# A change to a kernel

A Trainium2 kernel in Tile for eight cores. Each change is traced through the code before it is run; then its result is given, and at the end why.

## The inputs

From the reference program:

~~~python
D_MODEL = 1024
BATCH = 1
SEQ = 512
DEPTH = 1
ATTN_HEADS = 8
ATTN_HEAD_DIM = 64
ATTN_WIDTH = ATTN_HEADS * ATTN_HEAD_DIM
GMLP_GROUPS = 8
GMLP_GROUP_DIM = 64
GMLP_WIDTH = GMLP_GROUPS * GMLP_GROUP_DIM
MIX_WIDTH = ATTN_WIDTH + GMLP_WIDTH
IN_COLS = 3 * ATTN_WIDTH + 2 * GMLP_WIDTH
Q_BLOCK = 128
GMLP_CHUNK = 128
PEER_HEADS = 8
PEER_N_KEYS = 128
PEER_N_EXPERTS = PEER_N_KEYS * PEER_N_KEYS
PEER_QUERY_DIM = 256
PEER_HALF = PEER_QUERY_DIM // 2
PEER_TOPK = 16
PEER_TOKEN_BLOCK = 128
PLE_DIM = 256
LN_EPS = 1e-5
DEEPNORM_ALPHA = (2.0 * DEPTH) ** 0.25
DEEPNORM_BETA = (8.0 * DEPTH) ** -0.25
kernel_name = "hybrid_sb_attn_gmlp_peer_deepnorm"
_drawn_inputs = setup_float32
def setup_float32(seed: int = 0) -> dict:
    key = jax.random.key(0)
    ks = jax.random.split(key, 24)
    f32 = jnp.float32
    n = lambda k, shape, s: jax.random.normal(k, shape, f32) * s
    L = DEPTH
    return {
        "x": n(ks[0], (BATCH, SEQ, D_MODEL), 1.0),
        "p": n(ks[1], (DEPTH, BATCH, SEQ, PLE_DIM), 1.0),
        "w_in": n(ks[2], (L, D_MODEL, IN_COLS), D_MODEL ** -0.5),
        "attn_out_g": 1.0 + n(ks[3], (L, ATTN_WIDTH), 0.05),
        "gmlp_vn_g": 1.0 + n(ks[4], (L, GMLP_WIDTH), 0.05),
        "gmlp_vn_b": n(ks[5], (L, GMLP_WIDTH), 0.02),
        "gmlp_ws": n(ks[6], (L, GMLP_GROUPS, GMLP_CHUNK, GMLP_CHUNK), GMLP_CHUNK ** -0.5),
        "gmlp_bs": 1.0 + n(ks[7], (L, GMLP_GROUPS, GMLP_CHUNK), 0.1),
        "gmlp_out_g": 1.0 + n(ks[8], (L, GMLP_WIDTH), 0.05),
        "w_out": n(ks[9], (L, MIX_WIDTH, D_MODEL), MIX_WIDTH ** -0.5 * DEEPNORM_BETA),
        "ln1_g": 1.0 + n(ks[10], (L, D_MODEL), 0.05),
        "ln1_b": n(ks[11], (L, D_MODEL), 0.02),
        "peer_wq": n(ks[12], (L, D_MODEL, PEER_HEADS * PEER_QUERY_DIM), D_MODEL ** -0.5),
        "peer_subkeys": n(ks[13], (L, PEER_HEADS, 2, PEER_N_KEYS, PEER_HALF), PEER_HALF ** -0.5),
        "peer_u": n(ks[14], (L, PEER_N_EXPERTS, D_MODEL), D_MODEL ** -0.5),
        "peer_v": n(ks[15], (L, PEER_N_EXPERTS, D_MODEL), DEEPNORM_BETA),
        "ln2_g": 1.0 + n(ks[16], (L, D_MODEL), 0.05),
        "ln2_b": n(ks[17], (L, D_MODEL), 0.02),
        "ple_wproj": n(ks[18], (L, PLE_DIM, D_MODEL), PLE_DIM ** -0.5 * DEEPNORM_BETA),
        "ple_wgate": n(ks[19], (L, D_MODEL, D_MODEL), D_MODEL ** -0.5),
        "ple_bgate": n(ks[20], (L, D_MODEL), 0.02),
        "ln3_g": 1.0 + n(ks[21], (L, D_MODEL), 0.05),
        "ln3_b": n(ks[22], (L, D_MODEL), 0.02),
    }
def setup_float32(seed=0):
    import zlib
    import numpy as np
    out = dict(_drawn_inputs(seed))
    spreads = {}
    factors = {'gmlp_vn_b': 3.793, 'ln2_b': 2.969, 'ple_bgate': 29.207, 'ln3_b': 2.835}
    for name, (base, spread) in spreads.items():
        noise = np.random.default_rng([zlib.crc32(name.encode()), seed]).standard_normal(out[name].shape)
        drawn = base * np.exp(spread * noise) if base else spread * noise
        out[name] = __import__('jax').numpy.asarray(drawn.astype(out[name].dtype))
    for name, factor in factors.items():
        out[name] = (out[name] * factor).astype(out[name].dtype)
    return out
def setup_inputs():
    return {k: jnp.asarray(v).astype(jnp.bfloat16) for k, v in setup_float32(0).items()}
~~~

## The kernel

This version passes the check below. Lines that stand in the diff are not repeated here, as marked.

~~~python
from concourse import mybir
import concourse.bass as bass
BF = mybir.dt.bfloat16
F32 = mybir.dt.float32
F16 = mybir.dt.float16
I32 = mybir.dt.int32
ALU = mybir.AluOpType
ACT = mybir.ActivationFunctionType
RG = [list(range(8))]
CORES = ("core_a", "core_b", "hbm")
ALPHA = 2.0 ** 0.25
# ... lines 12 to 18 stand in the diff
        "gmlp_ws": (None, CORES, None, None),
        "gmlp_bs": (None, CORES, None),
        "peer_wq": (None, None, CORES),
        "peer_subkeys": (None, CORES, None, None, None),
        "peer_u": (None, CORES, None),
        "peer_v": (None, CORES, None),
    }
def kernel(tc, ins, outs):
    nc = tc.nc
# ... lines 28 to 34 stand in the diff
    def P(shape, dt, name, tag, bufs):
        return ps.tile(shape, dt, name=name, tag=tag, bufs=bufs)
    def Z(shape, name, dt=F32):
        return P(shape, dt, name, "z", 4)
    def M(shape, name, dt=F32):
        return P(shape, dt, name, "m", 2)
# ... lines 41 to 53 stand in the diff
    gb = T([40, 128], BF, "gb")
    for i, nm in enumerate(("ln1_g", "ln1_b", "ln2_g", "ln2_b")):
        dma(out=gb[i * 8:i * 8 + 8, :], in_=ins[nm][0].rearrange("(k p) -> k p", p=128))
    dma(out=gb[32:40, 0:64], in_=ins["attn_out_g"][0].rearrange("(k p) -> k p", p=64))
    dma(out=gb[32:40, 64:128], in_=ins["gmlp_out_g"][0].rearrange("(k p) -> k p", p=64))
    vng = T([128, 64], BF, "vng")
    vnb = T([128, 64], BF, "vnb")
    dma(out=vng[:], in_=ins["gmlp_vn_g"][0].partition_broadcast(128))
# ... lines 62 to 82 stand in the diff
            r = T([128, 512], BF, "r_" + nm, tag=tag)
# ... lines 84 to 101 stand in the diff
    ntri = T([128, 128], F16, "ntri")
    nc.gpsimd.memset(ntri[:], -1.0)
    nc.gpsimd.affine_select(out=ntri[:], in_=ntri[:], compare_op=ALU.is_ge, fill=0.0, base=0, pattern=[[-1, 128]], channel_multiplier=1)
    none_ = T([128, 128], F16, "none_")
    nc.gpsimd.memset(none_[:], -1.0)
# ... lines 107 to 152 stand in the diff
        nc.vector.tensor_mul(wT[:], pws[:], wmask[:])
        pgb = TP([128, 40], "pgb")
# ... lines 155 to 205 stand in the diff
        nc.vector.tensor_scalar(out=gmv[:], in0=gtot[:], scalar1=1.0 / 512, scalar2=None, op0=ALU.mult)
        gvar = T([128, 4], F32, "gvar")
        nc.vector.tensor_mul(gvar[:], gmv[:, :, 0], gmv[:, :, 0])
        nc.vector.tensor_sub(gvar[:], gmv[:, :, 1], gvar[:])
# ... lines 210 to 308 stand in the diff
        skT = T([128, 2, 128], BF, "skT")
        nc.vector.tensor_copy(skT[:], psk[:])
        wqT = T([128, 2, 8, 128], BF, "wqT", tag="oa0")
        for pp in range(2):
            pq = TP([128, 8, 128], "pq")
# ... lines 314 to 319 stand in the diff
            for kk in range(2):
# ... lines 321 to 333 stand in the diff
        wg3 = ins["ple_wgate"][0].rearrange("(k p) c -> p k c", p=128)
# ... lines 335 to 357 stand in the diff
        nc.vector.tensor_scalar(out=ia[:], in0=ti[:, :, 0, :], scalar1=127, scalar2=7, op0=ALU.bitwise_and, op1=ALU.logical_shift_left)
        nc.vector.tensor_scalar(out=ib[:], in0=ti[:, :, 1, :], scalar1=127, scalar2=None, op0=ALU.bitwise_and)
        mx = T([128, 4], F32, "mx")
        nc.vector.tensor_add(mx[:], top[:, :, 0, 0], top[:, :, 1, 0])
        v1 = T([128, 4, 16], F32, "v1")
        nc.vector.tensor_sub(v1[:], top[:, :, 0, :], mx[:].unsqueeze(2).to_broadcast([128, 4, 16]))
        groups = ((0, 1, 16), (1, 1, 8), (2, 2, 5), (4, 4, 3), (8, 8, 1))
        NC_ = 54
        cand = T([128, 4, NC_], F32, "cand")
        code = T([128, 4, NC_], I32, "code")
        o = 0
        for i0, ni, nj in groups:
            for dst, s1, s2, op in ((cand, v1[:], top[:, :, 1, :], ALU.add), (code, ia[:], ib[:], ALU.bitwise_or)):
                nc.vector.tensor_tensor(
                    out=dst[:, :, o:o + ni * nj].rearrange("p h (i j) -> p h i j", i=ni),
                    in0=s1[:, :, i0:i0 + ni].unsqueeze(3).to_broadcast([128, 4, ni, nj]),
                    in1=s2[:, :, 0:nj].unsqueeze(2).to_broadcast([128, 4, ni, nj]), op=op)
# ... lines 375 to 386 stand in the diff
        key = msk
        nc.vector.scalar_tensor_tensor(
# ... lines 389 to 399 stand in the diff
        nc.vector.tensor_scalar(out=abi[:, :, 1, :], in0=ki, scalar1=127, scalar2=None, op0=ALU.bitwise_and)
        graw = T([128, 4, 16], F32, "graw")
        nc.vector.tensor_scalar(out=graw[:].bitcast(I32), in0=ki, scalar1=-16384, scalar2=None, op0=ALU.bitwise_and)
        gz = T([128, 4], F32, "gz")
        nc.vector.tensor_reduce(out=gz[:], in_=graw[:], axis=mybir.AxisListType.X, op=ALU.add)
        nc.vector.reciprocal(gz[:], gz[:])
        keys = T([64, 4, 2, 3, 16], F16, "keys")
        for u in range(2):
# ... lines 408 to 432 stand in the diff
            def bc(v):
                return kT3[:, v, tt * 16:tt * 16 + 16].unsqueeze(1).to_broadcast([128, 128, 16])
            nc.vector.tensor_tensor(out=oa[:], in0=iorep[:], in1=bc(0), op=ALU.is_equal)
            nc.vector.tensor_tensor(out=ob[:], in0=iorep[:], in1=bc(1), op=ALU.is_equal)
# ... lines 437 to 450 stand in the diff
                    nc.tensor.matmul(pf[dh][:], at[:, a].rearrange("p r t -> p (r t)"), vw[a // 8][:, a % 8, dh * 512:dh * 512 + 512], start=a == 0, stop=a == 15)
# ... lines 452 to 458 stand in the diff
        y2 = T([128, 512], F32, "y2", tag="yy")
# ... lines 460 to 468 stand in the diff
        nc.vector.tensor_add(x2n[:], x2n[:], rows["ln2_b"][:])
        pgt = Z([128, 512], "pgt")
        for dh in range(2):
# ... lines 472 to 480 stand in the diff
        nc.vector.scalar_tensor_tensor(out=y3[:], in0=x2n[:], scalar=ALPHA, in1=tg[:], op0=ALU.mult, op1=ALU.add, accum_out=st3[:, 0:1])
        mv3, rs3 = layer_norm_stats(y3, st3, "3")
# ... lines 483 to 493 stand in the diff
~~~

## The check

Each version is built for the chip and then run in the instruction-level simulator with its race detector on. The run must end, and the outputs must be finite and agree with the reference within bounds. A version can fail by a data race, a semaphore race, a deadlock, NaN or inf, wrong values, a read of memory that it has not written, or a refusal by the build. The simulator fills memory that was never written with NaN and refuses most reads of bytes that still belong to an earlier tile. Tile gives a tile its slot at its first write; tiles of one tag take their slots in the order in which the code first writes them, while other ready work may be reordered; a deadlock over slots is found when the kernel is built.

## Change 1, to the kernel above

~~~diff
--- before.py
+++ after.py
@@ -12,7 +12,6 @@
 EPS = 1e-5
 def input_shard_spec():
     return {
-        "x": (None, CORES, None),
         "p": (None, None, CORES, None),
         "gmlp_vn_g": (None, CORES),
         "gmlp_vn_b": (None, CORES),
@@ -28,7 +27,8 @@
     out = outs[0]
     pid = nc.sync.partition_id()
     with tc.tile_pool(name="sb", bufs=1) as sb, tc.psum_pool(name="ps", bufs=1) as ps:
-        _body(tc, nc, ins, out, pid, sb, ps)
+        with tc.manual_schedule():
+            _body(tc, nc, ins, out, pid, sb, ps)
 def _body(tc, nc, ins, out, pid, sb, ps):
     def T(shape, dt, name, **kw):
         return sb.tile(shape, dt, name=name, **kw)
@@ -41,13 +41,19 @@
     def TP(shape, name, dt=BF):
         return P(shape, dt, name, "tp", 2)
     dma = nc.sync.dma_start
-    x_nat = T([128, 512], BF, "x_nat")
+    from concourse.masks import make_identity
+    idb = T([128, 128], BF, "idb")
+    make_identity(nc, idb[:])
+    warm = T([128, 512], BF, "warm", tag="e1")
+    nc.vector.memset(warm[:], 0.0)
+    nc.scalar.preload_act_table(ACT.Gelu)
+    xf = T([128, 4, 1024], BF, "xf", tag="Fr")
     xs = ins["x"][0]
-    for dh in range(2):
-        dma(out=x_nat[dh * 64:dh * 64 + 64, :], in_=xs[:, dh * 512:dh * 512 + 512])
+    for tt in range(4):
+        dma(out=xf[:, tt, :], in_=xs[tt * 128:tt * 128 + 128, :])
     win = T([128, 8, 8, 64], BF, "win", tag="or")
     w3 = ins["w_in"][0].rearrange("(k p) c -> p k c", p=128)
-    for slot, seg in ((0, 0), (1, 3), (2, 1), (3, 2), (4, 4)):
+    for slot, seg in ((4, 4), (3, 2), (1, 3), (0, 0), (2, 1)):
         dma(out=win[:, :, slot, :], in_=w3[:, :, bass.ds(pid * 64 + seg * 512, 64)])
     wsn = T([128, 128], BF, "wsn")
     dma(out=wsn[:], in_=ins["gmlp_ws"][0, 0])
@@ -62,21 +68,26 @@
     dma(out=vnb[:], in_=ins["gmlp_vn_b"][0].partition_broadcast(128))
     bsr = T([1, 128], BF, "bsr")
     dma(out=bsr[:], in_=ins["gmlp_bs"][0])
-    wor = T([128, 8, 1024], BF, "wor", tag="wor")
-    wo2 = ins["w_out"][0].rearrange("(g s d) c -> g d s c", g=2, s=8)
-    for s in range(0, 8, 2):
-        for g in range(2):
-            dma(out=wor[g * 64:g * 64 + 64, s:s + 2, :], in_=wo2[g, :, s:s + 2, :])
+    x_nat = T([128, 512], BF, "x_nat")
+    for dh in range(2):
+        dma(out=x_nat[dh * 64:dh * 64 + 64, :], in_=xs[bass.ds(pid * 64, 64), dh * 512:dh * 512 + 512])
     skn = T([128, 2, 128], BF, "skn")
     dma(out=skn[:], in_=ins["peer_subkeys"][0, 0].rearrange("p n k -> n p k"))
     wqn = T([128, 8, 256], BF, "wqn", tag="oa1")
     wq3 = ins["peer_wq"][0].rearrange("(k p) c -> p k c", p=128)
-    for s in range(0, 8, 4):
-        dma(out=wqn[:, s:s + 4, :], in_=wq3[:, s:s + 4, :])
+    for k in range(0, 8, 4):
+        dma(out=wqn[:, k:k + 4, :], in_=wq3[:, k:k + 4, :])
+    wor = T([128, 8, 1024], BF, "wor", tag="wor")
+    wo2 = ins["w_out"][0].rearrange("(g s d) c -> g d s c", g=2, s=8)
+    for k in range(0, 8, 2):
+        for g in range(2):
+            dma(out=wor[g * 64:g * 64 + 64, k:k + 2, :], in_=wo2[g, :, k:k + 2, :])
     un = [T([128, 8, 1024], BF, f"un{i}") for i in range(2)]
+    vw = [T([128, 8, 1024], BF, f"vw{i}") for i in range(2)]
     u3 = ins["peer_u"][0].rearrange("(a b) d -> b a d", b=128)
-    for a in range(16):
-        dma(out=un[a // 8][:, a % 8, :], in_=u3[:, a, :])
+    v3 = ins["peer_v"][0].rearrange("(a b) d -> b a d", b=128)
+    for a in range(8):
+        dma(out=un[0][:, a, :], in_=u3[:, a, :])
     rows = {}
     def load_rows(names):
         for nm, tag in names:
@@ -84,18 +95,6 @@
             for dh in range(2):
                 dma(out=r[dh * 64:dh * 64 + 64, :], in_=ins[nm][0, dh * 512:dh * 512 + 512].partition_broadcast(64))
             rows[nm] = r
-    load_rows((("ln1_g", "rg"), ("ln1_b", "rb")))
-    bgr = T([1, 1024], BF, "bgr")
-    dma(out=bgr[:], in_=ins["ple_bgate"][:, :])
-    pn = T([64, 256], BF, "pn")
-    dma(out=pn[:], in_=ins["p"][0, 0])
-    wpj = T([128, 2, 1024], BF, "wpj", tag="ga", bufs=2)
-    dma(out=wpj[:], in_=ins["ple_wproj"][0].rearrange("(k p) c -> p k c", p=128))
-    from concourse.masks import make_identity
-    idb = T([128, 128], BF, "idb")
-    make_identity(nc, idb[:])
-    idh = T([128, 128], F16, "idh")
-    nc.vector.tensor_copy(idh[:], idb[:])
     zneg = T([128, 128], BF, "zneg")
     nc.gpsimd.memset(zneg[:], 0.0)
     nc.gpsimd.affine_select(out=zneg[:], in_=zneg[:], compare_op=ALU.is_gt, fill=-30000.0, base=0, pattern=[[1, 128]], channel_multiplier=-1)
@@ -107,46 +106,82 @@
     wmask = T([128, 128], BF, "wmask")
     nc.gpsimd.memset(wmask[:], 1.0)
     nc.gpsimd.affine_select(out=wmask[:], in_=wmask[:], compare_op=ALU.is_ge, fill=0.0, base=0, pattern=[[1, 128]], channel_multiplier=-1)
-    pairm = T([128, 128], F32, "pairm")
-    for h in range(2):
-        sl = slice(h * 64, h * 64 + 64)
-        for c in range(2):
-            nc.vector.tensor_scalar(out=pairm[sl, c * 64:c * 64 + 64], in0=idb[sl, sl], scalar1=1.0 / 1024, scalar2=None, op0=ALU.mult)
-    sel = T([128, 2], BF, "sel")
-    nc.gpsimd.memset(sel[:], 0.0)
-    nc.gpsimd.memset(sel[0:64, 0:1], 1.0 / 512)
-    nc.gpsimd.memset(sel[64:128, 1:2], 1.0 / 512)
+    onesel = T([128, 1], BF, "onesel")
+    nc.gpsimd.memset(onesel[:], 1.0 / 512)
     ones1 = T([1, 64], BF, "ones1")
     nc.gpsimd.memset(ones1[:], 1.0)
     epst = T([128, 1], F32, "epst")
     nc.gpsimd.memset(epst[:], EPS)
     iotn = T([128, 128], I32, "iotn")
     nc.gpsimd.iota(iotn[:], [[1, 128]], base=0, channel_multiplier=0)
-    iorep = T([128, 128, 16], F16, "iorep")
+    iorep = T([128, 128, 16], F16, "iorep", tag="iorep")
     nc.gpsimd.iota(iorep[:], [[1, 128], [0, 16]], base=0, channel_multiplier=0, allow_small_or_imprecise_dtypes=True)
-    warm = T([128, 512], BF, "warm", tag="e1")
-    nc.vector.memset(warm[:], 0.0)
-    xT = [T([128, 8, 4, 64], BF, f"xT{i}", tag=f"gr{i}") for i in range(2)]
+    idh = T([128, 128], F16, "idh")
+    nc.vector.tensor_copy(idh[:], idb[:])
+    pairm = T([128, 128], F32, "pairm")
+    for h in range(2):
+        sl = slice(h * 64, h * 64 + 64)
+        for c in range(2):
+            nc.vector.tensor_scalar(out=pairm[sl, c * 64:c * 64 + 64], in0=idb[sl, sl], scalar1=1.0 / 1024, scalar2=None, op0=ALU.mult)
     stall = T([128, 8, 8], F32, "stall")
-    mixr = T([128, 8, 64], F16, "mixr")
+    mixg = T([128, 8, 64], F16, "mixg")
+    mixa = T([128, 8, 64], F16, "mixa")
     x1A = [T([128, 8, 4, 64], F16, f"x1A{i}") for i in range(2)]
     keyr = T([64, 8, 48], F16, "keyr")
-    with tc.collective(replica_groups=RG, shared_outs=[t[:] for t in xT + [stall, mixr] + x1A + [keyr]], sems=7) as cc:
+    with tc.collective(replica_groups=RG, shared_outs=[t[:] for t in [stall, mixg, mixa] + x1A + [keyr]], sems=6) as cc:
         sems = list(cc.sems)
         def send(dst, src, **kw):
             s = sems.pop(0)
             inc = cc.remote_dma_broadcast_einops(dst, src, remote_sem=s, **kw)
-            cc.wait_inc(s, inc, acquire=[dst])
-        pxt = TP([128, 4, 2, 64], "pxt")
-        for c in range(4):
-            nc.tensor.transpose(pxt[:, c], x_nat[:, c * 128:c * 128 + 128], idb[:])
-        xl = T([128, 2, 4, 64], BF, "xl", tag="xl")
-        for dh in range(2):
-            (nc.vector.tensor_copy if dh == 0 else nc.scalar.copy)(xl[:, dh], pxt[:, :, dh, :])
-            send(xT[dh][:], xl[:, dh], repeat="R p c t -> S p R c t")
+            return lambda: cc.wait_inc(s, inc, acquire=[dst])
         pw = M([128, 512], "pw")
-        for i in range(10):
+        for i in range(6):
             nc.tensor.matmul(pw[:], warm[:, 0:128], warm[:], start=True, stop=True)
+        xT = [T([128, 4, 512], BF, f"xT{i}", tag=f"gr{i}") for i in range(2)]
+        for tt in range(4):
+            px = Z([128, 8, 128], f"px{tt}", BF)
+            for k in range(8):
+                nc.tensor.transpose(px[:, k], xf[:, tt, k * 128:k * 128 + 128], idb[:])
+            for i in range(2):
+                eng = nc.vector.tensor_copy if (tt + i) % 2 == 0 else nc.scalar.copy
+                eng(xT[i][:, :, tt * 128:tt * 128 + 128], px[:, i * 4:i * 4 + 4])
+        psV = M([128, 4, 128], "psV")
+        for tt in range(4):
+            for k in range(8):
+                nc.tensor.matmul(psV[:, tt, :], xT[k // 4][:, k % 4, tt * 128:tt * 128 + 128], win[:, k, 3:5, :], start=k == 0, stop=k == 7)
+        psA = Z([128, 512], "psA")
+        psB = Z([64, 512], "psB")
+        for k in range(8):
+            nc.tensor.matmul(psA[:], win[:, k, 0:2, :], xT[k // 4][:, k % 4, :], start=k == 0, stop=k == 7)
+        for k in range(8):
+            nc.tensor.matmul(psB[:], win[:, k, 2, :], xT[k // 4][:, k % 4, :], start=k == 0, stop=k == 7)
+        gv = T([128, 4, 64], F16, "gv")
+        nc.scalar.activation(gv[:], psV[:, :, 64:128], ACT.Gelu)
+        vh = T([128, 4, 64], F16, "vh")
+        nc.vector.tensor_copy(vh[:], psV[:, :, 0:64])
+        gst = T([128, 4, 2], F32, "gst")
+        gsq = T([128, 4, 64], F32, "gsq", tag="e0")
+        nc.vector.tensor_mul(gsq[:], gv[:], gv[:])
+        nc.vector.tensor_reduce(out=gst[:, :, 0], in_=gv[:], axis=mybir.AxisListType.X, op=ALU.add)
+        nc.vector.tensor_reduce(out=gst[:, :, 1], in_=gsq[:], axis=mybir.AxisListType.X, op=ALU.add)
+        rstall = send(stall[:], gst[:].rearrange("p a b -> p (a b)"), repeat="R p f -> S p R f")
+        gu = T([128, 512], F16, "gu", tag="fs2")
+        nc.scalar.activation(gu[64:128, :], psA[64:128, :], ACT.Gelu)
+        qT = T([128, 512], F16, "qT", tag="fs0")
+        kT = T([128, 512], F16, "kT", tag="fs1")
+        nc.vector.tensor_scalar(out=qT[0:64], in0=psA[0:64, :], scalar1=0.125, scalar2=None, op0=ALU.mult)
+        nc.scalar.preload_act_table(ACT.Softplus)
+        nc.vector.tensor_copy(kT[0:64], psB[:])
+        zt = [None] * 4
+        sp = T([128, 4, 512], F16, "sp", tag="gr2")
+        for j in (3, 2, 1, 0):
+            w = 512 - 128 * j
+            z = Z([128, w], f"z{j}")
+            nc.tensor.matmul(z[:], kT[0:64, j * 128:j * 128 + 128], qT[0:64, j * 128:], start=True, stop=False, skip_group_check=True)
+            nc.tensor.matmul(z[:, 0:128], idb[:], zneg[:], start=False, stop=True, skip_group_check=True)
+            zt[j] = z
+            nc.scalar.activation(sp[:, j, 0:w], z[:], ACT.Softplus)
+        nc.scalar.preload_act_table_set("natural_log_exp_and_others")
         pws = TP([128, 128], "pws")
         nc.tensor.transpose(pws[:], wsn[:], idb[:])
         wT = T([128, 128], BF, "wT")
@@ -155,51 +190,9 @@
         nc.tensor.transpose(pgb[:], gb[:], idb[0:40, 0:40])
         gbT = T([128, 40], F32, "gbT")
         nc.vector.tensor_copy(gbT[:], pgb[:])
-        def xk(k):
-            return xT[k // 4][:, :, k % 4, :]
-        psA = Z([128, 512], "psA")
-        psB = Z([64, 512], "psB")
-        for k in range(8):
-            nc.tensor.matmul(psA[:], win[:, k, 0:2, :], xk(k), start=k == 0, stop=k == 7)
-            nc.tensor.matmul(psB[:], win[:, k, 2, :], xk(k), start=k == 0, stop=k == 7)
-        psV = M([128, 4, 128], "psV")
-        for tt in range(4):
-            for k in range(8):
-                for u in range(2):
-                    nc.tensor.matmul(psV[u * 64:u * 64 + 64, tt, :], xT[k // 4][:, 2 * tt + u, k % 4, :], win[:, k, 3:5, :], start=k == 0, stop=k == 7)
-        qT = T([128, 512], F16, "qT", tag="fs0")
-        kT = T([128, 512], F16, "kT", tag="fs1")
-        nc.vector.tensor_scalar(out=qT[0:64], in0=psA[0:64, :], scalar1=0.125, scalar2=None, op0=ALU.mult)
-        nc.scalar.copy(kT[0:64], psB[:])
-        vh = T([128, 4, 64], F16, "vh")
-        nc.vector.tensor_copy(vh[:], psV[:, :, 0:64])
-        gv = T([128, 4, 64], F16, "gv")
-        nc.scalar.activation(gv[:], psV[:, :, 64:128], ACT.Gelu)
-        gu = T([128, 512], F16, "gu", tag="fs2")
-        nc.scalar.activation(gu[64:128, :], psA[64:128, :], ACT.Gelu)
-        zt = []
-        for j in range(4):
-            w = 512 - 128 * j
-            z = Z([128, w], f"z{j}")
-            nc.tensor.matmul(z[:], kT[0:64, j * 128:j * 128 + 128], qT[0:64, j * 128:], start=True, stop=False, skip_group_check=True)
-            nc.tensor.matmul(z[:, 0:128], idb[:], zneg[:], start=False, stop=True, skip_group_check=True)
-            zt.append(z)
-        sp = T([128, 4, 512], F16, "sp", tag="gr2")
-        for j in (3, 2, 1, 0):
-            w = 512 - 128 * j
-            nc.scalar.activation(sp[:, j, 0:w], zt[j][:], ACT.Softplus)
-        gst = T([128, 4, 2], F32, "gst")
-        gsq = T([128, 4, 64], F32, "gsq", tag="e0")
-        nc.vector.tensor_mul(gsq[:], gv[:], gv[:])
-        nc.vector.tensor_reduce(out=gst[:, :, 0], in_=gv[:], axis=mybir.AxisListType.X, op=ALU.add)
-        nc.vector.tensor_reduce(out=gst[:, :, 1], in_=gsq[:], axis=mybir.AxisListType.X, op=ALU.add)
-        send(stall[:], gst[:].rearrange("p a b -> p (a b)"), repeat="R p f -> S p R f")
-        for i in (3, 2, 1, 0):
-            for j in range(3, i - 1, -1):
-                w = 512 - 128 * j
-                off = (j - i) * 128
-                nc.tensor.matmul(zt[i][:, off:off + w], (ntri if i == j else none_)[:], sp[:, j, 0:w], start=False, stop=j == i, skip_group_check=True)
-        nc.scalar.preload_act_table_set("natural_log_exp_and_others")
+        ax = T([128, 512], F32, "ax", tag="tg")
+        nc.vector.tensor_scalar(out=ax[:], in0=x_nat[:], scalar1=ALPHA, scalar2=None, op0=ALU.mult)
+        rstall()
         gtot = T([128, 4, 2], F32, "gtot")
         nc.vector.tensor_reduce(out=gtot[:].rearrange("p a b -> p (a b)"), in_=stall[:].rearrange("p r f -> p f r"), axis=mybir.AxisListType.X, op=ALU.add)
         gmv = T([128, 4, 2], F32, "gmv")
@@ -210,99 +203,36 @@
         grs = T([128, 4], F32, "grs")
         nc.scalar.activation(grs[:], gvar[:], ACT.Ln, bias=epst[:])
         nc.scalar.activation(grs[:], grs[:], ACT.Exp, scale=-0.5)
-        aT = T([128, 4, 512], F16, "aT", tag="gr3")
-        for i in (0, 1, 2, 3):
-            w = 512 - 128 * i
-            nc.scalar.activation(aT[:, i, 0:w], zt[i][:], ACT.Exp)
-        psO = M([64, 512], "psO")
-        for i in range(4):
-            w = 512 - 128 * i
-            nc.tensor.matmul(psO[:, i * 128:], vh[:, i, :], aT[:, i, 0:w], start=i == 0, stop=i == 3, skip_group_check=True)
         vln = T([128, 4, 64], F32, "vln", tag="e0")
         for c in range(4):
             nc.vector.tensor_scalar(out=vln[:, c, :], in0=gv[:, c, :], scalar1=gmv[:, c, 0:1], scalar2=grs[:, c:c + 1], op0=ALU.subtract, op1=ALU.mult)
         nc.vector.tensor_mul(vln[:], vln[:], vng[:].unsqueeze(1).to_broadcast([128, 4, 64]))
         vlh = T([128, 4, 64], F16, "vlh")
         nc.vector.tensor_add(vlh[:], vln[:], vnb[:].unsqueeze(1).to_broadcast([128, 4, 64]))
+        aT = T([128, 4, 512], F16, "aT", tag="gr3")
+        psO = M([64, 512], "psO")
+        nc.tensor.matmul(psO[:], warm[:, 0:64], warm[:], start=True, stop=False, skip_group_check=True)
+        for i in (3, 2, 1, 0):
+            w = 512 - 128 * i
+            for j in range(3, i - 1, -1):
+                wj = 512 - 128 * j
+                off = (j - i) * 128
+                nc.tensor.matmul(zt[i][:, off:off + wj], (ntri if i == j else none_)[:], sp[:, j, 0:wj], start=False, stop=j == i, skip_group_check=True)
+            nc.scalar.activation(aT[:, i, 0:w], zt[i][:], ACT.Exp)
         psG = M([128, 512], "psG")
         for c in range(4):
             nc.tensor.matmul(psG[64:128, c * 128:c * 128 + 128], vlh[:, c, :], wT[:], start=True, stop=False, skip_group_check=True)
             nc.tensor.matmul(psG[64:128, c * 128:c * 128 + 128], ones1[:], bsr[:], start=False, stop=True, skip_group_check=True)
         mixT = T([128, 512], F16, "mixT", tag="fs3")
         nc.vector.tensor_mul(mixT[64:128, :], gu[64:128, :], psG[64:128, :])
-        nc.scalar.copy(mixT[0:64, :], psO[:])
-        send(mixr[:], mixT[:], rearrange="R p (S t) -> S p R t")
-        wos = T([128, 8, 1024], F16, "wos", tag="gh")
-        for s in range(8):
-            nc.vector.tensor_scalar(out=wos[:, s, :], in0=wor[:, s, :], scalar1=gbT[:, 32 + s:33 + s], scalar2=None, op0=ALU.mult)
-        msq = T([128, 8, 64], BF, "msq", tag="e1")
-        nc.vector.tensor_mul(msq[:], mixr[:], mixr[:])
-        psS = M([128, 2], "psS")
-        for s in range(8):
-            for dh in range(2):
-                nc.tensor.matmul(psS[dh * 64:dh * 64 + 64, :], msq[:, s, :], sel[:], start=s == 0, stop=s == 7)
-        psPa = Z([128, 512], "psPa")
-        psPg = Z([128, 512], "psPg")
-        for s in range(8):
-            for dh in range(2):
-                for g, pp in ((0, psPa), (1, psPg)):
-                    nc.tensor.matmul(pp[dh * 64:dh * 64 + 64, :], mixr[g * 64:g * 64 + 64, s, :], wos[g * 64:g * 64 + 64, s, dh * 512:dh * 512 + 512], start=s == 0, stop=s == 7)
-        rms = T([128, 2], F32, "rms")
-        nc.scalar.activation(rms[:], psS[:], ACT.Ln, bias=epst[:])
-        nc.scalar.activation(rms[:], rms[:], ACT.Exp, scale=-0.5)
-        def layer_norm_stats(y, st, nm):
-            sq = T([128, 512], BF, "sq", bufs=1)
-            nc.scalar.activation(sq[:], y[:], ACT.Square, accum_out=st[:, 1:2])
-            pst = M([128, 2], "pst" + nm)
-            nc.tensor.matmul(pst[:], pairm[:], st[:], start=True, stop=True)
-            mv = T([128, 2], F32, "mv" + nm)
-            nc.vector.tensor_copy(mv[:], pst[:])
-            var = T([128, 1], F32, "var" + nm)
-            nc.vector.tensor_mul(var[:], mv[:, 0:1], mv[:, 0:1])
-            nc.vector.tensor_sub(var[:], mv[:, 1:2], var[:])
-            rs = T([128, 1], F32, "rs" + nm)
-            nc.scalar.activation(rs[:], var[:], ACT.Ln, bias=epst[:])
-            nc.scalar.activation(rs[:], rs[:], ACT.Exp, scale=-0.5)
-            return mv, rs
-        y1 = T([128, 512], F32, "y1", tag="yy")
-        st1 = T([128, 2], F32, "st1")
-        ax = T([128, 512], F32, "ax", tag="tg")
-        nc.vector.tensor_scalar(out=ax[:], in0=x_nat[:], scalar1=ALPHA, scalar2=None, op0=ALU.mult)
-        nc.vector.scalar_tensor_tensor(out=y1[:], in0=psPa[:], scalar=rms[:, 0:1], in1=ax[:], op0=ALU.mult, op1=ALU.add)
-        nc.vector.scalar_tensor_tensor(out=y1[:], in0=psPg[:], scalar=rms[:, 1:2], in1=y1[:], op0=ALU.mult, op1=ALU.add, accum_out=st1[:, 0:1])
-        mv1, rs1 = layer_norm_stats(y1, st1, "1")
-        z1 = T([128, 512], F16, "z1", tag="zz")
-        nc.vector.tensor_scalar(out=z1[:], in0=y1[:], scalar1=mv1[:, 0:1], scalar2=rs1[:], op0=ALU.subtract, op1=ALU.mult)
-        def transpose_affine(z, dst, goff, nm):
-            pt = TP([128, 4, 2, 64], "pt" + nm, F16)
-            for c in range(4):
-                nc.tensor.transpose(pt[:, c], z[:, c * 128:c * 128 + 128], idh[:])
-            for dh in range(2):
-                for c in range(4):
-                    k = dh * 4 + c
-                    g, b = gbT[:, goff + k:goff + k + 1], gbT[:, goff + 8 + k:goff + 9 + k]
-                    if dh == 0:
-                        nc.vector.tensor_scalar(out=dst[:, k, :], in0=pt[:, c, dh], scalar1=g, scalar2=b, op0=ALU.mult, op1=ALU.add)
-                    else:
-                        nc.scalar.activation(dst[:, k, :], pt[:, c, dh], ACT.Identity, bias=b, scale=g)
-        x1T = T([128, 8, 64], F16, "x1T", tag="xxT")
-        transpose_affine(z1, x1T, 0, "1")
-        for dh in range(2):
-            send(x1A[dh][:], x1T[:, dh * 4:dh * 4 + 4, :], repeat="R p c t -> S p R c t")
-        x1n = T([128, 512], F32, "x1n", tag="xn")
-        nc.gpsimd.tensor_tensor(out=x1n[:], in0=z1[:], in1=rows["ln1_g"][:], op=ALU.mult)
-        nc.gpsimd.tensor_tensor(out=x1n[:], in0=x1n[:], in1=rows["ln1_b"][:], op=ALU.add)
-        ppT = TP([128, 2, 64], "ppT")
-        for k in range(2):
-            nc.tensor.transpose(ppT[:, k, :], pn[:, k * 128:k * 128 + 128], idb[0:64, 0:64])
-        pT = T([128, 2, 64], BF, "pT")
-        nc.vector.tensor_copy(pT[:], ppT[:])
-        pps = M([128, 512], "pps")
-        for k in range(2):
-            for dh in range(2):
-                nc.tensor.matmul(pps[dh * 64:dh * 64 + 64, :], pT[:, k, :], wpj[:, k, dh * 512:dh * 512 + 512], start=k == 0, stop=k == 1)
-        pph = T([128, 512], F16, "pph")
-        nc.scalar.mul(pph[:], pps[:], 0.5)
+        rmg = send(mixg[64:128], mixT[64:128, :], rearrange="R p (S t) -> S p R t")
+        for i in (3, 2, 1, 0):
+            c0 = i * 128
+            nc.tensor.matmul(psO[:, c0:], vh[:, i, :], aT[:, i, 0:512 - c0], start=False, stop=i == 0, skip_group_check=True)
+        mixO = T([64, 512], F16, "mixO")
+        nc.vector.tensor_copy(mixO[:, 0:256], psO[:, 0:256])
+        nc.scalar.copy(mixO[:, 256:512], psO[:, 256:512])
+        rma = send(mixa[0:64], mixO[:], rearrange="R p (S t) -> S p R t")
         psk = TP([128, 2, 128], "psk")
         for pp in range(2):
             nc.tensor.transpose(psk[:, pp, :], skn[:, pp, :], idb[:])
@@ -314,6 +244,82 @@
             for k in range(8):
                 nc.tensor.transpose(pq[:, k, :], wqn[:, k, pp * 128:pp * 128 + 128], idb[:])
             (nc.vector.tensor_copy if pp == 0 else nc.scalar.copy)(wqT[:, pp], pq[:])
+        wos = T([128, 8, 1024], F16, "wos", tag="gh")
+        for s in range(8):
+            nc.vector.tensor_scalar(out=wos[:, s, :], in0=wor[:, s, :], scalar1=gbT[:, 32 + s:33 + s], scalar2=None, op0=ALU.mult)
+        rmg()
+        msq = T([128, 8, 64], BF, "msq", tag="e1")
+        nc.vector.tensor_mul(msq[64:128], mixg[64:128], mixg[64:128])
+        psP, psS = [None, None], [None, None]
+        rms = T([128, 2], F32, "rms")
+        def wout(g, mix):
+            sl = slice(g * 64, g * 64 + 64)
+            psS[g] = TP([128, 1], f"psS{g}", F32)
+            for s in range(8):
+                for dh in range(2):
+                    nc.tensor.matmul(psS[g][dh * 64:dh * 64 + 64, :], msq[sl, s, :], onesel[sl], start=s == 0, stop=s == 7)
+            psP[g] = M([128, 512], f"psP{g}")
+            for s in range(8):
+                for dh in range(2):
+                    nc.tensor.matmul(psP[g][dh * 64:dh * 64 + 64, :], mix[sl, s, :], wos[sl, s, dh * 512:dh * 512 + 512], start=s == 0, stop=s == 7)
+            nc.scalar.activation(rms[:, g:g + 1], psS[g][:], ACT.Ln, bias=epst[:])
+            nc.scalar.activation(rms[:, g:g + 1], rms[:, g:g + 1], ACT.Exp, scale=-0.5)
+        wout(1, mixg)
+        y1 = T([128, 512], F32, "y1", tag="yy")
+        st1 = T([128, 2], F32, "st1")
+        nc.vector.scalar_tensor_tensor(out=ax[:], in0=psP[1][:], scalar=rms[:, 1:2], in1=ax[:], op0=ALU.mult, op1=ALU.add)
+        rma()
+        nc.vector.tensor_mul(msq[0:64], mixa[0:64], mixa[0:64])
+        wout(0, mixa)
+        nc.vector.scalar_tensor_tensor(out=y1[:], in0=psP[0][:], scalar=rms[:, 0:1], in1=ax[:], op0=ALU.mult, op1=ALU.add, accum_out=st1[:, 0:1])
+        junk = T([1, 8], F16, "junk")
+        dma(out=junk[:], in_=mixa[0:1, 0, 0:8])
+        for a in range(8, 16):
+            dma(out=un[1][:, a - 8, :], in_=u3[:, a, :])
+        load_rows((("ln1_g", "rg"), ("ln1_b", "rb")))
+        def ft(a, eng):
+            pu = Z([128, 8, 128], f"pu{a}", BF)
+            for k in range(8):
+                nc.tensor.transpose(pu[:, k, :], un[a // 8][:, a % 8, k * 128:k * 128 + 128], idb[:])
+            (nc.vector.tensor_copy if eng == 0 else nc.scalar.copy)(un[a // 8][:, a % 8, :], pu[:].rearrange("p k b -> p (k b)"))
+        def layer_norm_stats(y, st, nm):
+            sq = T([128, 512], BF, "sq", bufs=1)
+            nc.scalar.activation(sq[:], y[:], ACT.Square, accum_out=st[:, 1:2])
+            pst = TP([128, 2], "pst" + nm, F32)
+            nc.tensor.matmul(pst[:], pairm[:], st[:], start=True, stop=True)
+            mv = T([128, 2], F32, "mv" + nm)
+            nc.vector.tensor_copy(mv[:], pst[:])
+            nvar = T([128, 1], F32, "nvar" + nm)
+            nc.vector.scalar_tensor_tensor(out=nvar[:], in0=mv[:, 0:1], scalar=mv[:, 0:1], in1=mv[:, 1:2], op0=ALU.mult, op1=ALU.subtract)
+            rs = T([128, 1], F32, "rs" + nm)
+            nc.scalar.activation(rs[:], nvar[:], ACT.Ln, bias=epst[:], scale=-1.0)
+            nc.scalar.activation(rs[:], rs[:], ACT.Exp, scale=-0.5)
+            return mv, rs
+        ft(0, 0)
+        ft(1, 0)
+        mv1, rs1 = layer_norm_stats(y1, st1, "1")
+        z1 = T([128, 512], F16, "z1", tag="zz")
+        nc.vector.tensor_scalar(out=z1[:], in0=y1[:], scalar1=mv1[:, 0:1], scalar2=rs1[:], op0=ALU.subtract, op1=ALU.mult)
+        ft(2, 0)
+        ft(3, 1)
+        def transpose_affine(z, dst, goff, nm):
+            pt = TP([128, 4, 2, 64], "pt" + nm, F16)
+            for c in range(4):
+                nc.tensor.transpose(pt[:, c], z[:, c * 128:c * 128 + 128], idh[:])
+            for dh in range(2):
+                for c in range(4):
+                    k = dh * 4 + c
+                    g, b = gbT[:, goff + k:goff + k + 1], gbT[:, goff + 8 + k:goff + 9 + k]
+                    if c < 2:
+                        nc.vector.tensor_scalar(out=dst[dh][:, c, :], in0=pt[:, c, dh], scalar1=g, scalar2=b, op0=ALU.mult, op1=ALU.add)
+                    else:
+                        nc.scalar.activation(dst[dh][:, c, :], pt[:, c, dh], ACT.Identity, bias=b, scale=g)
+        x1T = [T([128, 4, 64], F16, f"x1T{i}", tag=f"xxT{i}") for i in range(2)]
+        transpose_affine(z1, x1T, 0, "1")
+        rx = [send(x1A[dh][:], x1T[dh][:], repeat="R p c t -> S p R c t") for dh in range(2)]
+        x1n = T([128, 512], F32, "x1n", tag="xn")
+        nc.gpsimd.tensor_tensor(out=x1n[:], in0=z1[:], in1=rows["ln1_g"][:], op=ALU.mult)
+        nc.gpsimd.tensor_tensor(out=x1n[:], in0=x1n[:], in1=rows["ln1_b"][:], op=ALU.add)
         wp = T([128, 8, 256], F16, "wp", tag="ga", bufs=2)
         for k2 in range(4):
             pwp = M([128, 2, 256], "pwp")
@@ -321,13 +327,12 @@
                 for pp in range(2):
                     nc.tensor.matmul(pwp[:, kk, pp * 128:pp * 128 + 128], wqT[:, pp, k2 * 2 + kk, :], skT[:, pp, :], start=True, stop=True)
             (nc.vector.tensor_copy if k2 % 2 == 0 else nc.scalar.copy)(wp[:, k2 * 2:k2 * 2 + 2, :], pwp[:])
-        for a in range(16):
-            pu = TP([128, 8, 128], "pu")
-            for k in range(8):
-                nc.tensor.transpose(pu[:, k, :], un[a // 8][:, a % 8, k * 128:k * 128 + 128], idb[:])
-            (nc.vector.tensor_copy if a % 2 == 0 else nc.scalar.copy)(un[a // 8][:, a % 8, :], pu[:].rearrange("p k b -> p (k b)"))
-        vw = [T([128, 8, 1024], BF, f"vw{i}") for i in range(2)]
-        v3 = ins["peer_v"][0].rearrange("(a b) d -> b a d", b=128)
+        for a in range(4, 16):
+            ft(a, a % 2)
+        nc.scalar.preload_act_table(ACT.Gelu)
+        rx[0]()
+        rx[1]()
+        dma(out=junk[:], in_=x1A[1][0:1, 0, 0, 0:8])
         for a in range(16):
             dma(out=vw[a // 8][:, a % 8, :], in_=v3[:, a, :])
         wgt = T([128, 8, 1024], BF, "wgt", tag="wor")
@@ -335,23 +340,38 @@
         for k in range(8):
             dma(out=wgt[:, k, :], in_=wg3[:, k, :])
         load_rows((("ln2_g", "e0"), ("ln2_b", "e1"), ("ln3_g", "rg"), ("ln3_b", "rb")))
-        psc = [Z([128, 2, 256], f"psc{i}") for i in range(2)]
+        bgr = T([1, 1024], BF, "bgr")
+        dma(out=bgr[:], in_=ins["ple_bgate"][:, :])
+        pn = T([64, 256], BF, "pn")
+        dma(out=pn[:], in_=ins["p"][0, 0])
+        wpj = T([128, 2, 1024], BF, "wpj", tag="iorep")
+        dma(out=wpj[:], in_=ins["ple_wproj"][0].rearrange("(k p) c -> p k c", p=128))
+        gh = T([128, 16, 8, 64], F16, "gh", tag="gh")
+        def hstep(a):
+            ph = Z([128, 512], "ph")
+            for k in range(8):
+                nc.tensor.matmul(ph[:], un[a // 8][:, a % 8, k * 128:k * 128 + 128], x1A[k // 4][:, :, k % 4, :], start=k == 0, stop=k == 7)
+            nc.scalar.activation(gh[:, a].rearrange("p r t -> p (r t)"), ph[:], ACT.Gelu)
+        psc = [Z([128, 256], f"psc{i}") for i in range(4)]
         for tt in range(4):
             for k in range(8):
                 for u in range(2):
-                    nc.tensor.matmul(psc[tt // 2][u * 64:u * 64 + 64, tt % 2, :], x1A[k // 4][:, 2 * tt + u, k % 4, :], wp[:, k, :], start=k == 0, stop=k == 7)
+                    nc.tensor.matmul(psc[tt][u * 64:u * 64 + 64, :], x1A[k // 4][:, 2 * tt + u, k % 4, :], wp[:, k, :], start=k == 0, stop=k == 7)
         pk = T([128, 4, 2, 128], F32, "pk", tag="ob0")
-        for i in range(2):
-            nc.vector.scalar_tensor_tensor(
-                out=pk[:, 2 * i:2 * i + 2].rearrange("p a b c -> p (a b) c").bitcast(I32), in0=psc[i][:].rearrange("p a (b c) -> p (a b) c", b=2).bitcast(I32),
-                scalar=-128, in1=iotn[:].unsqueeze(1).to_broadcast([128, 4, 128]), op0=ALU.bitwise_and, op1=ALU.bitwise_or)
         top = T([128, 4, 2, 16], F32, "top")
         pk2a = T([128, 4, 2, 128], F32, "pk2a", tag="ob1")
         for tt in range(4):
+            nc.vector.scalar_tensor_tensor(
+                out=pk[:, tt].bitcast(I32), in0=psc[tt][:].rearrange("p (b c) -> p b c", b=2).bitcast(I32),
+                scalar=-128, in1=iotn[:].unsqueeze(1).to_broadcast([128, 2, 128]), op0=ALU.bitwise_and, op1=ALU.bitwise_or)
             for pp in range(2):
                 nc.vector.max(out=top[:, tt, pp, 0:8], in_=pk[:, tt, pp])
+            for pp in range(2):
                 nc.vector.match_replace(out=pk2a[:, tt, pp], in_to_replace=top[:, tt, pp, 0:8], in_values=pk[:, tt, pp], imm_value=-3.0e38)
+            for pp in range(2):
                 nc.vector.max(out=top[:, tt, pp, 8:16], in_=pk2a[:, tt, pp])
+        for a in range(0, 3):
+            hstep(a)
         ti = top[:].bitcast(I32)
         ia = T([128, 4, 16], I32, "ia")
         ib = T([128, 4, 16], I32, "ib")
@@ -375,12 +395,20 @@
             o += ni * nj
         gexp = T([128, 4, NC_], F32, "gexp")
         nc.scalar.activation(gexp[:], cand[:], ACT.Exp)
+        nc.scalar.preload_act_table(ACT.Gelu)
+        for a in range(3, 7):
+            hstep(a)
         th = T([128, 4, 16], F32, "th")
-        for tt in range(4):
-            c2 = T([128, NC_], F32, "c2", tag="c2", bufs=4)
-            nc.vector.max(out=th[:, tt, 0:8], in_=cand[:, tt])
-            nc.vector.match_replace(out=c2[:], in_to_replace=th[:, tt, 0:8], in_values=cand[:, tt], imm_value=-3.0e38)
-            nc.vector.max(out=th[:, tt, 8:16], in_=c2[:])
+        def top16(dst, src, imm):
+            tmp = T([128, 4, NC_], F32, "c2", tag="c2", bufs=1)
+            for p0 in (0, 2):
+                for tt in (p0, p0 + 1):
+                    nc.vector.max(out=dst[:, tt, 0:8], in_=src[:, tt])
+                for tt in (p0, p0 + 1):
+                    nc.vector.match_replace(out=tmp[:, tt], in_to_replace=dst[:, tt, 0:8], in_values=src[:, tt], imm_value=imm)
+                for tt in (p0, p0 + 1):
+                    nc.vector.max(out=dst[:, tt, 8:16], in_=tmp[:, tt])
+        top16(th, cand, -3.0e38)
         msk = T([128, 4, NC_], F32, "msk", tag="cm")
         nc.vector.tensor_tensor(out=msk[:], in0=cand[:], in1=th[:, :, 15:16].to_broadcast([128, 4, NC_]), op=ALU.is_ge)
         nc.vector.tensor_mul(msk[:], msk[:], gexp[:])
@@ -389,11 +417,7 @@
             out=key[:].rearrange("p a b -> p (a b)").bitcast(I32), in0=msk[:].rearrange("p a b -> p (a b)").bitcast(I32), scalar=-16384,
             in1=code[:].rearrange("p a b -> p (a b)"), op0=ALU.bitwise_and, op1=ALU.bitwise_or)
         k16 = T([128, 4, 16], F32, "k16")
-        for tt in range(4):
-            c3 = T([128, NC_], F32, "c3", tag="c2", bufs=4)
-            nc.vector.max(out=k16[:, tt, 0:8], in_=key[:, tt])
-            nc.vector.match_replace(out=c3[:], in_to_replace=k16[:, tt, 0:8], in_values=key[:, tt], imm_value=-1.0)
-            nc.vector.max(out=k16[:, tt, 8:16], in_=c3[:])
+        top16(k16, key, -1.0)
         ki = k16[:].bitcast(I32)
         abi = T([128, 4, 2, 16], I32, "abi")
         nc.vector.tensor_scalar(out=abi[:, :, 0, :], in0=ki, scalar1=16383, scalar2=7, op0=ALU.bitwise_and, op1=ALU.logical_shift_right)
@@ -408,25 +432,22 @@
             sl = slice(u * 64, u * 64 + 64)
             nc.vector.tensor_copy(keys[:, :, u, 0:2, :], abi[sl])
             nc.vector.tensor_mul(keys[:, :, u, 2, :], graw[sl], gz[sl].unsqueeze(2).to_broadcast([64, 4, 16]))
-        send(keyr[:], keys[:].rearrange("p u w v k -> p (u w) (v k)"), rearrange="R q S f -> S q R f")
+        rkey = send(keyr[:], keys[:].rearrange("p u w v k -> p (u w) (v k)"), rearrange="R q S f -> S q R f")
+        rkey()
     Gr = [T([128, 8, 16, 16], F16, f"Gr{i}", tag=f"gr{i}") for i in range(4)]
-    Fr = T([128, 8, 512], F16, "Fr")
+    Fr = T([128, 8, 512], F16, "Fr", tag="Fr")
     Or = T([128, 8, 512], BF, "Or", tag="or")
     with tc.collective(replica_groups=RG, shared_outs=[t[:] for t in Gr + [Fr, Or]], sems=13) as cc:
         sems = list(cc.sems)
-        gh = T([128, 16, 8, 64], F16, "gh", tag="gh")
-        for a in range(16):
-            ph = M([128, 512], "ph")
-            for k in range(8):
-                nc.tensor.matmul(ph[:], un[a // 8][:, a % 8, k * 128:k * 128 + 128], x1A[k // 4][:, :, k % 4, :], start=k == 0, stop=k == 7)
-            nc.scalar.activation(gh[:, a].rearrange("p r t -> p (r t)"), ph[:], ACT.Gelu)
-        pkt = TP([128, 3, 64], "pkt", F16)
         kv = T([64, 3, 8, 16], F16, "kv")
         nc.vector.tensor_copy(kv[:], keyr[:].rearrange("p r (v k) -> p v r k", v=3))
+        pkt = TP([128, 3, 64], "pkt", F16)
         for v in range(3):
             nc.tensor.transpose(pkt[:, v, :], kv[:, v].rearrange("p r k -> p (r k)"), idh[0:64, 0:64])
         kT3 = T([128, 3, 64], F16, "kT3")
         nc.vector.tensor_copy(kT3[:], pkt[:])
+        hstep(7)
+        rG = []
         for tt in range(4):
             oa = T([128, 128, 16], F16, "oa", tag=f"oa{tt % 2}")
             ob = T([128, 128, 16], F16, "ob", tag=f"ob{tt % 2}")
@@ -437,14 +458,21 @@
             nc.vector.tensor_tensor(out=oa[:], in0=oa[:], in1=bc(2), op=ALU.mult)
             gs = T([128, 8, 16, 16], F16, "gs", tag="ga", bufs=2)
             for q in range(4):
-                pg = TP([128, 4, 128], "pg", F32)
+                pg = (TP if q % 2 == 0 else M)([128, 4, 128], "pg", F32)
                 for t in range(4):
                     nc.tensor.matmul(pg[:, t, :], ob[:, :, q * 4 + t], oa[:, :, q * 4 + t], start=True, stop=True)
                 nc.scalar.copy(gs[:].rearrange("p s a t -> p (s a) t")[:, :, q * 4:q * 4 + 4], pg[:].rearrange("p t a -> p a t"))
-            send2(cc, sems, Gr[tt][:], gs[:], rearrange="R p S a t -> S p R a t")
+            rG.append(send2(cc, sems, Gr[tt][:], gs[:], rearrange="R p S a t -> S p R a t"))
+            for a in (8 + 2 * tt, 9 + 2 * tt):
+                hstep(a)
+        rF = []
         for tt in range(4):
+            rG[tt]()
             at = T([128, 16, 8, 16], F16, "at", tag="ga", bufs=2)
-            nc.vector.tensor_tensor(out=at[:], in0=gh[:, :, :, tt * 16:tt * 16 + 16], in1=Gr[tt][:].rearrange("p r a t -> p a r t"), op=ALU.mult)
+            grv = Gr[tt][:].rearrange("p r a t -> p a r t")
+            for hf in range(2):
+                sl = slice(hf * 8, hf * 8 + 8)
+                nc.vector.tensor_tensor(out=at[:, sl], in0=gh[:, sl, :, tt * 16:tt * 16 + 16], in1=grv[:, sl], op=ALU.mult)
             pf = [Z([128, 512], f"pf{dh}") for dh in range(2)]
             for a in range(16):
                 for dh in range(2):
@@ -452,7 +480,22 @@
             for dh in range(2):
                 fs = T([128, 512], F16, "fs", tag=f"fs{(tt * 2 + dh) % 4}")
                 (nc.vector.tensor_copy if dh == 0 else nc.scalar.copy)(fs[:], pf[dh][:])
-                send2(cc, sems, Fr[dh * 64 + tt * 16:dh * 64 + tt * 16 + 16], fs[:], rearrange="R (S q) f -> S q R f")
+                rF.append(send2(cc, sems, Fr[dh * 64 + tt * 16:dh * 64 + tt * 16 + 16], fs[:], rearrange="R (S q) f -> S q R f"))
+            if tt == 2:
+                ppT = TP([128, 2, 64], "ppT")
+                for k in range(2):
+                    nc.tensor.transpose(ppT[:, k, :], pn[:, k * 128:k * 128 + 128], idb[0:64, 0:64])
+                pT = T([128, 2, 64], BF, "pT")
+                nc.vector.tensor_copy(pT[:], ppT[:])
+                pps = M([128, 512], "pps")
+                for k in range(2):
+                    for dh in range(2):
+                        nc.tensor.matmul(pps[dh * 64:dh * 64 + 64, :], pT[:, k, :], wpj[:, k, dh * 512:dh * 512 + 512], start=k == 0, stop=k == 1)
+                pph = T([128, 512], F16, "pph")
+                nc.scalar.mul(pph[:], pps[:], 0.5)
+        nc.scalar.preload_act_table_set("natural_log_exp_and_others")
+        for r in rF:
+            r()
         pr = Z([128, 512], "pr")
         for r in range(8):
             nc.tensor.matmul(pr[:], idh[:], Fr[:, r, :], start=r == 0, stop=r == 7)
@@ -460,9 +503,10 @@
         st2 = T([128, 2], F32, "st2")
         nc.vector.scalar_tensor_tensor(out=y2[:], in0=x1n[:], scalar=ALPHA, in1=pr[:], op0=ALU.mult, op1=ALU.add, accum_out=st2[:, 0:1])
         mv2, rs2 = layer_norm_stats(y2, st2, "2")
+        nc.scalar.preload_act_table(ACT.Tanh)
         z2 = T([128, 512], F16, "z2", tag="zz")
         nc.vector.tensor_scalar(out=z2[:], in0=y2[:], scalar1=mv2[:, 0:1], scalar2=rs2[:], op0=ALU.subtract, op1=ALU.mult)
-        x2T = T([128, 8, 64], F16, "x2T", tag="xxT")
+        x2T = [T([128, 4, 64], F16, f"x2T{i}", tag=f"xxT{i}") for i in range(2)]
         transpose_affine(z2, x2T, 16, "2")
         x2n = T([128, 512], F32, "x2n", tag="xn")
         nc.vector.tensor_mul(x2n[:], z2[:], rows["ln2_g"][:])
@@ -472,9 +516,10 @@
             nc.tensor.matmul(pgt[dh * 64:dh * 64 + 64, :], ones1[:], bgr[:, dh * 512:dh * 512 + 512], start=True, stop=False)
         for k in range(8):
             for dh in range(2):
-                nc.tensor.matmul(pgt[dh * 64:dh * 64 + 64, :], x2T[:, k, :], wgt[:, k, dh * 512:dh * 512 + 512], start=False, stop=k == 7)
+                nc.tensor.matmul(pgt[dh * 64:dh * 64 + 64, :], x2T[k // 4][:, k % 4, :], wgt[:, k, dh * 512:dh * 512 + 512], start=False, stop=k == 7)
         tg = T([128, 512], F32, "tg", tag="tg")
         nc.scalar.activation(tg[:], pgt[:], ACT.Tanh, scale=0.5)
+        nc.scalar.preload_act_table_set("natural_log_exp_and_others")
         nc.vector.scalar_tensor_tensor(out=tg[:], in0=tg[:], scalar=1.0, in1=pph[:], op0=ALU.add, op1=ALU.mult)
         y3 = T([128, 512], F32, "y3", tag="yy")
         st3 = T([128, 2], F32, "st3")
@@ -483,11 +528,11 @@
         nc.vector.scalar_tensor_tensor(out=y3[:], in0=y3[:], scalar=mv3[:, 0:1], in1=rows["ln3_g"][:], op0=ALU.subtract, op1=ALU.mult)
         ob_ = T([128, 512], BF, "ob_", tag="xl")
         nc.vector.scalar_tensor_tensor(out=ob_[:], in0=y3[:], scalar=rs3[:], in1=rows["ln3_b"][:], op0=ALU.mult, op1=ALU.add)
-        send2(cc, sems, Or[:], ob_[:], repeat="R p f -> S p R f")
+        send2(cc, sems, Or[:], ob_[:], repeat="R p f -> S p R f")()
         ov = out[0].rearrange("(r t) (h f) -> h t r f", r=8, h=2)
         for dh in range(2):
             dma(out=ov[dh], in_=Or[dh * 64:dh * 64 + 64])
 def send2(cc, sems, dst, src, **kw):
     s = sems.pop(0)
     inc = cc.remote_dma_broadcast_einops(dst, src, remote_sem=s, **kw)
-    cc.wait_inc(s, inc, acquire=[dst])
+    return lambda: cc.wait_inc(s, inc, acquire=[dst])
~~~

### Trace

1. The diff, in order.
 - `x` is replicated, and the body runs under `tc.manual_schedule()`.
 - `xf` (tag "Fr", 8 KiB) takes the whole of x. `x_nat` is sliced by `pid`.
 - DMAs are reordered, and `vw` is allocated early.
 - `sel` becomes `onesel`, and `iorep` gets tag "iorep".
 - Collective 1 has `sems=6` and shares `stall, mixg, mixa, x1A, keyr`. `send` now returns its wait.
 - `xT` is built locally (tags gr0, gr1). The psV/psA/psB, `zt`/`sp`, `psO` and `psG` code is reordered.
 - `wout` splits the output projection over "m" and "tp" PSUM slots.
 - `layer_norm_stats` uses `nvar` and a "tp" slot. `x1T` is split over xxT0/xxT1.
 - `wpj` moves from tag "ga" to tag "iorep", and its load moves below `rx[1]()`.
 - `hstep` uses "z". `psc` becomes four tiles, and `top16` uses one "c2" slot.
 - Collective 2 defers its waits; `pg` alternates tp/m; pps work moves to `tt == 2`.

2. Input slices. `xs[bass.ds(pid * 64, 64), ...]` gives core 0 rows 0..63, core 3 rows 192..255 and core 7 rows 448..511, the rows which the old shard held. `xf[:, tt, :]` covers rows 0, 128, 256 and 384 onward. `xT[i][:, :, tt*128:...]` takes four of the eight transposed blocks, so k=5 is `xT[1][:, 1]`, as `xT[k // 4][:, k % 4]` reads it. Both halves are written for every tt before psV.

3. Semaphore counts. Collective 1 sends stall, mixg, mixa, x1A twice and keyr, which is 6 pops for `sems=6`. Collective 2 sends 4 Gr, 8 Fr and 1 Or, which is 13. Each send owns its semaphore. Waits: `rstall()` precedes gtot, `rmg()` precedes the mixg square, `rma()` the mixa square, `rx[0]()` and `rx[1]()` precede psc, `rkey()` precedes kv, `rG[tt]()` precedes at, and the `rF` loop precedes pr. No received tile is read ahead of its wait.

4. Is half of mixg or mixa read unwritten? `wout(1, mixg)` uses `sl` 64..127, and the send writes `mixg[64:128]`. `wout(0, mixa)` uses 0..63, written by `mixO`. `msq` is written over the same halves before each use. `onesel` is full. The junk reads touch `mixa[0:1, 0, 0:8]` after `rma()` and x1A after `rx[1]()`. These are written bytes.

5. psO accumulation. `matmul(psO[:], warm[:, 0:64], warm[:], start=True, stop=False)` writes zeros to all 512 columns of one bank and sets the bits. The i=3 matmul then adds at columns 384..511, and i=0 adds at 0..511. psG takes the other "m" slot, so its starts clear another bank; the Trainium skill's PSUM page limits a clear to the bank written. `warm` (tag e1) is last read here, before `msq` takes e1.

6. PSUM slots in program order. "z": px0..px3 take 0..3, psA 0, psB 1, z3 2, z2 3, z1 0, z0 1. psA's readers `gu` and `qT` and psB's reader `kT` are all written above z1. "m": pw, psV, psO, psG, psP1, psP0; psV is read by gv and vh before psO, and psO by mixO before psP1. The four psc tiles fill "z"; each is read by its pk line before hstep(0). No cycle appears here.

7. Variance. `nvar` is mean² − E[y²], and Ln with `scale=-1.0` plus `epst` gives ln(var + eps). The value equals the old one.

8. Shared SBUF tags in program order. "Fr": xf's last read is the px transposes, long before Fr. "or": win is last read by psB, before Or. "wor": wor is last read in wos, before wgt. "gh": wos is last read in `wout(0, mixa)`, before hstep(0). "tg": ax is last read by y1, before tg. "e0"/"e1": vln and msq end before the ln2 rows. "rg"/"rb": the x1n lines read ln1 before ln3 arrives. "xxT": x1T is last read by the two sends, before x2T. Each first write stands below the last read of the previous holder.

9. Tag "iorep". The pool has `bufs=1`, so there is one slot of 4096 bytes; `iorep` is 128·16·2 = 4096 and `wpj` is 2·1024·2 = 4096. First holder: `nc.gpsimd.iota(iorep[:], ...)` near the start. Second holder: `dma(out=wpj[:], in_=ins["ple_wproj"]...)`, which stands before psc and thus before collective 2. When is iorep last read? The lines `in0=iorep[:], in1=bc(0)` and `in1=bc(1)` run for tt=0, 1, 2 and 3, all inside collective 2. So wpj's first write stands above all eight reads of iorep.

10. Can that write be put off? The slot is freed only after all accessors of iorep, the last being the tt=3 is_equal into ob. Those need kT3, from pkt, from kv, from keyr, which comes from the psc chain. All of these stand after the wpj load. The whole body is now under `manual_schedule()`, so the order written is the order kept: at the wpj DMA the slot is held, and the instructions that would free it lie behind it. Previously wpj had tag "ga" with two slots and was loaded first, so no such claim existed. If the builder placed only a wait on the sync queue instead, later sync instructions would stand behind it; which queue carries the remote sends is not printed. The printed order already makes an allocation depend on a later release.

11. Could it be an overwrite rather than a stall? Tile tracks the slot, so wpj is not given live bytes; the outcome is a cycle over the slot, found when the kernel is built.

12. Space. un and vw take 64 KiB, gh and wor 32, gr 16, oa/ob 16, x1A 8, or and Fr 16, ga 8 and iorep 4, plus small tiles, well below about 208 KiB.

13. Weighing. Semaphores, halves, PSUM slots and other tags close. The remaining fault is the order of wpj against iorep in one slot, which is met at build, before any value is computed. The forecast is a slot deadlock, with some doubt over how manual scheduling treats a first write ahead of a release.

Verdict before the run: it deadlocks (chance of passing: 19 in 100).

### Result

The version passed the check.

## Why change 1 passed

A near version was refused by the build:

~~~text
ValueError: Not enough space for pool "sb" with 210.59375 kb per partition, max_allocated=0 in MemoryType.SB. There was 207.8740234375 kb per partition left
Pool allocated at kernel.py:34
~~~

From that version to this one:

~~~diff
--- before.py
+++ after.py
@@ -115,5 +115,5 @@
     iotn = T([128, 128], I32, "iotn")
     nc.gpsimd.iota(iotn[:], [[1, 128]], base=0, channel_multiplier=0)
-    iorep = T([128, 128, 16], F16, "iorep")
+    iorep = T([128, 128, 16], F16, "iorep", tag="iorep")
     nc.gpsimd.iota(iorep[:], [[1, 128], [0, 16]], base=0, channel_multiplier=0, allow_small_or_imprecise_dtypes=True)
     idh = T([128, 128], F16, "idh")
@@ -212,4 +212,5 @@
         aT = T([128, 4, 512], F16, "aT", tag="gr3")
         psO = M([64, 512], "psO")
+        nc.tensor.matmul(psO[:], warm[:, 0:64], warm[:], start=True, stop=False, skip_group_check=True)
         for i in (3, 2, 1, 0):
             w = 512 - 128 * i
@@ -228,7 +229,5 @@
         for i in (3, 2, 1, 0):
             c0 = i * 128
-            nc.tensor.matmul(psO[:, c0:c0 + 128], vh[:, i, :], aT[:, i, 0:128], start=True, stop=i == 0, skip_group_check=True)
-            if i < 3:
-                nc.tensor.matmul(psO[:, c0 + 128:], vh[:, i, :], aT[:, i, 128:512 - c0], start=False, stop=i == 0, skip_group_check=True)
+            nc.tensor.matmul(psO[:, c0:], vh[:, i, :], aT[:, i, 0:512 - c0], start=False, stop=i == 0, skip_group_check=True)
         mixO = T([64, 512], F16, "mixO")
         nc.vector.tensor_copy(mixO[:, 0:256], psO[:, 0:256])
@@ -346,5 +345,5 @@
         pn = T([64, 256], BF, "pn")
         dma(out=pn[:], in_=ins["p"][0, 0])
-        wpj = T([128, 2, 1024], BF, "wpj", tag="wpj")
+        wpj = T([128, 2, 1024], BF, "wpj", tag="iorep")
         dma(out=wpj[:], in_=ins["ple_wproj"][0].rearrange("(k p) c -> p k c", p=128))
         gh = T([128, 16, 8, 64], F16, "gh", tag="gh")
@@ -483,5 +482,5 @@
                 (nc.vector.tensor_copy if dh == 0 else nc.scalar.copy)(fs[:], pf[dh][:])
                 rF.append(send2(cc, sems, Fr[dh * 64 + tt * 16:dh * 64 + tt * 16 + 16], fs[:], rearrange="R (S q) f -> S q R f"))
-            if tt == 0:
+            if tt == 2:
                 ppT = TP([128, 2, 64], "ppT")
                 for k in range(2):
~~~

The place most likely to break is the `iorep` slot. `dma(out=wpj[:], ...)` stands before the eight `is_equal` reads of `iorep[:]`, so the load must wait for the `tt` = 3 reads on Vector.

It closes because those reads need nothing behind the load on Sync. The printed `dma` calls after it are only the output stores. The reads do need the `keyr` send, which stands after the load; its queue is not printed, and the pass shows that it does not wait behind the load. `vw`, `wgt`, the rows, `bgr` and `pn` stand before it. The first consumer of `wpj` is `pps`, under `if tt == 2:` in the second loop, after every `is_equal` and every `pg` matmul. The waits run one way. That manual order binds each engine's queue and not all engines together is likely; the pass fits it.

The near version gave `wpj` its own tag, 2·1024·2 = 4096 bytes. The message asks for 210.59375 KiB where 207.8740234375 is left. Sharing the slot gives 206.59375, with about 1.28 to spare. The rule is the message's space limit.

The near version also wrote `psO` with a `start=True` for each block. By the Trainium skill's PSUM page a first matmul clears the bits of the whole bank in its quadrants, so block 2's start would let its next matmul overwrite block 3's sum at columns 384 to 511 (not run). The `warm` matmul here starts the bank once, with zeros.

On a chip. No chip run of this version is shown, and a pass in the simulator leaves that open.

The trace in hindsight. Step 10 went wrong: "the order written is the order kept". It took the manual schedule to be one sequence over all engines, so that Vector could not pass a waiting Sync load. It had itself raised the alternative, a wait on the sync queue, and then left it. Listing the `dma` calls after `wpj` would have shown only the `ov` stores, and listing the readers of `wpj` would have shown `pps` after the last `is_equal`. Its doubt about the remote sends does not supply a cycle, as the pass shows. Step 11 is right that Tile protects the live bytes but wrong that the outcome is a cycle: it is a wait that ends. Step 13 repeats the error when it calls the order of `wpj` against `iorep` a fault.

Step 12 is false too: "well below about 208 KiB". Its listed items make 164 KiB, but the small tiles add about 42.6, and only about 1.28 KiB remain by the message.

Step 6 gives a true order but for `psV` does not check the pair that shares a slot: with two "m" slots `psO` follows `pw`, and it is `psG` that follows `psV`; the readers `gv` and `vh` stand before both. Step 5 is right about `psO`.

To carry over. When, under `manual_schedule()`, a load takes the only slot of a tag whose old readers stand later in the code, list what follows the load on its own queue and where its data is first read; it is a deadlock if an old reader depends on, or is queued behind, one of these.
